# A change to a kernel

A Trainium2 kernel in Tile for eight cores. Each change is traced through the code before it is run; then its result is given, and at the end why.

## The inputs

From the reference program:

~~~python
D_MODEL = 1024
BATCH = 1
SEQ = 2048
DEPTH = 1
MIX_WIDTH = D_MODEL
ATT_WIDTH = MIX_WIDTH // 2
CONV_WIDTH = MIX_WIDTH - ATT_WIDTH
ATT_HEADS = 4
ATT_DH = ATT_WIDTH // (2 * ATT_HEADS)
ATT_VH = 2 * ATT_DH
CONV_GROUPS = 8
CONV_K = 3
D_FF = ((8 * D_MODEL // 3 + 255) // 256) * 256
N_BUCKETS = 32
MAX_DISTANCE = 128
Q_BLOCK = 128
EPS = 1e-6
IN_WIDTH = 3 * ATT_WIDTH + 3 * CONV_WIDTH
kernel_name = 'hybrid_diffattn_shortconv_encoder'
_drawn_inputs = setup_float32
def setup_float32(seed: int = 0) -> dict:
    key = jax.random.key(0)
    ks = jax.random.split(key, 20)
    f32 = jnp.float32
    nrm = lambda k, shape, scale: jax.random.normal(k, shape, f32) * scale
    return {
        'x': jax.random.normal(ks[0], (BATCH, SEQ, D_MODEL), f32),
        'norm_mix_g': 1.0 + nrm(ks[1], (DEPTH, D_MODEL), 0.02),
        'w_in': nrm(ks[2], (DEPTH, D_MODEL, IN_WIDTH), D_MODEL ** -0.5),
        'lambda_q1': nrm(ks[3], (DEPTH, ATT_DH), 0.1),
        'lambda_k1': nrm(ks[4], (DEPTH, ATT_DH), 0.1),
        'lambda_q2': nrm(ks[5], (DEPTH, ATT_DH), 0.1),
        'lambda_k2': nrm(ks[6], (DEPTH, ATT_DH), 0.1),
        'subln_g': 1.0 + nrm(ks[7], (DEPTH, ATT_VH), 0.02),
        'rel_bias': nrm(ks[8], (N_BUCKETS, ATT_HEADS), 0.5),
        'conv_w': nrm(ks[9], (DEPTH, CONV_K, CONV_WIDTH), CONV_K ** -0.5),
        'w_out': nrm(ks[10], (DEPTH, MIX_WIDTH, D_MODEL), MIX_WIDTH ** -0.5),
        'norm_ffn_g': 1.0 + nrm(ks[11], (DEPTH, D_MODEL), 0.02),
        'w_gate': nrm(ks[12], (DEPTH, D_MODEL, D_FF), D_MODEL ** -0.5),
        'w_up': nrm(ks[13], (DEPTH, D_MODEL, D_FF), D_MODEL ** -0.5),
        'w_down': nrm(ks[14], (DEPTH, D_FF, D_MODEL), D_FF ** -0.5),
        'final_g': 1.0 + nrm(ks[15], (D_MODEL,), 0.02),
    }
def setup_float32(seed=0):
    import zlib
    import numpy as np
    out = dict(_drawn_inputs(seed))
    spreads = {}
    factors = {'lambda_q1': 4.691,
     'lambda_k1': 3.414,
     'lambda_q2': 8.0,
     'subln_g': 5.848,
     'norm_ffn_g': 4.87,
     'final_g': 2.859}
    for name, (base, spread) in spreads.items():
        noise = np.random.default_rng([zlib.crc32(name.encode()), seed]).standard_normal(out[name].shape)
        drawn = base * np.exp(spread * noise) if base else spread * noise
        out[name] = __import__('jax').numpy.asarray(drawn.astype(out[name].dtype))
    for name, factor in factors.items():
        out[name] = (out[name] * factor).astype(out[name].dtype)
    return out
def setup_inputs():
    return {k: jnp.asarray(v).astype(jnp.bfloat16) for k, v in setup_float32(0).items()}
~~~

## The kernel

This version passes the check below. Parts that the changes do not touch are left out, as marked.

~~~python
import math
from contextlib import ExitStack
import numpy as np
import ml_dtypes
import concourse.bass as bass
import concourse.tile as tile
from concourse import mybir
from concourse.bass_isa import ReduceOp
from concourse.libnrt import PhysicalAddress, get_dma_mask_from_physical, logical_to_physical_core_id
F32 = mybir.dt.float32
BF = mybir.dt.bfloat16
ACT = mybir.ActivationFunctionType
OP = mybir.AluOpType
AX = mybir.AxisListType
ET = mybir.EngineType
D, S, R = 1024, 2048, 256
H, NF, DFF = 4, 22, 2816
EPS = 1e-6
VP = 130
VO, QO, NO, CW = R, R + 2 * VP, 2 * R + 2 * VP, 2 * R + 2 * VP + 4
SAFE = 56.0
EVERY = [list(range(8))]
def input_shard_spec():
    return {"x": (None, ("core_a", "core_b", "hbm"), None)}
def _bucket(rel):
    n_half, max_exact = 16, 8
    ret = np.where(rel > 0, n_half, 0).astype(np.int32)
    n = np.abs(rel).astype(np.int32)
    nf = np.maximum(n, 1).astype(np.float32)
    large = max_exact + (
        np.log(nf / np.float32(max_exact)) / np.float32(math.log(128 / max_exact)) * np.float32(n_half - max_exact)
    ).astype(np.int32)
    large = np.minimum(large, n_half - 1)
    return ret + np.where(n < max_exact, n, large)
def _tables():
# ... lines 36 to 39 left out
    for p in range(8):
        for a in range(2):
            first = p // 4 * 4 + 2 * a
            per_core[p, :, a * 8 : a * 8 + 8] = (np.arange(8) < first)[None, :]
            per_core[p, :, 16 + a] = first > 0
            per_core[p, :, 18 + a] = first + 2 < 8
# ... lines 46 to 49 left out
def kernel(tc, ins, outs):
    nc = tc.nc
    out = outs[0][:]
    ins = {k: v[:] for k, v in ins.items()}
    onehot_np, per_core_np = _tables()
    onehot_d = nc.inline_tensor(onehot_np.astype(ml_dtypes.bfloat16), name="onehot")
    core_d = nc.inline_tensor(per_core_np, name="percore")
    ident_d = nc.inline_tensor(np.eye(128, dtype=np.float32).astype(ml_dtypes.bfloat16), name="ident")
    scratch = nc.dram_tensor("bias_rows", [128, 512], BF)
    x = ins["x"][0]
    w_in, w_out = ins["w_in"][0], ins["w_out"][0]
    w_gate, w_up, w_down = ins["w_gate"][0], ins["w_up"][0], ins["w_down"][0]
    with ExitStack() as st:
        cp = st.enter_context(tc.sbuf_pool(name="const", bufs=1))
        wp = st.enter_context(tc.sbuf_pool(name="wts", bufs=10))
        ps = st.enter_context(tc.psum_pool(name="ps", bufs=3))
        sa = ExitStack()
        ap = sa.enter_context(tc.sbuf_pool(name="attn", bufs=1))
        wk = sa.enter_context(tc.sbuf_pool(name="work", bufs=2))
        st.enter_context(tc.manual_schedule(engines={ET.PE, ET.Activation, ET.DVE}))
        x_sb = cp.tile([128, 2, D], BF, name="x_sb")
        core = cp.tile([128, 32], F32, name="core")
        ident = cp.tile([128, 128], BF, name="ident")
        vec = ap.tile([32, 128], BF, name="vec")
        relb = cp.tile([32, 1], BF, name="relb")
        far = cp.tile([128, 2], BF, name="far")
        onehot = ap.tile([32, 512], BF, name="onehot")
        relrow = cp.tile([1, 32], BF, name="relrow")
        lam_v = ap.tile([128, 4, 64], BF, name="lam_v")
        fg = cp.tile([128, D], BF, name="fg")
        wi = w_in.rearrange("(t p) n -> p t n", p=128)
        w_k = wp.tile([128, 8, 512], BF, name="w", tag="w")
        for rt in range(2):
            nc.sync.dma_start(out=x_sb[:, rt, :], in_=x[rt * 128 : (rt + 1) * 128, :])
        nc.sync.dma_start(out=ident[:], in_=ident_d[:])
        nc.sync.dma_start(out=vec[0:8, :], in_=ins["norm_mix_g"][0].rearrange("(t p) -> t p", p=128))
        for i in range(2):
            nc.sync.dma_start(out=w_k[:, :, i * 256 : (i + 1) * 256], in_=wi[:, :, 512 + i * 256 : 768 + i * 256])
        def big():
            return ps.tile([128, 2, 512], F32, name="s", tag="s")
        def bank(i):
            return ps.tile([128, 512], F32, name=f"acc{i}", tag=f"acc{i}", bufs=1)
        warm = wk.tile([128, 512], BF, name="warm", tag="sg")
        nc.vector.memset(warm[:], 0.0)
        def busy(n):
            wps = big()[:, 0, :]
            for _ in range(n):
                nc.tensor.matmul(wps, warm[:, 0:128], warm[:], start=True, stop=True)
        busy(9)
        pid = nc.partition_id()
        head = pid % 4
        base = (pid // 4) * 4
        def load_w(src):
            t = wp.tile([128, 8, 512], BF, name="w", tag="w")
            nc.sync.dma_start(out=t[:, :, : src.shape[-1]], in_=src)
            return t
        nc.sync.dma_start(out=core[:], in_=core_d[bass.ds(pid, 1), :, :].rearrange("o p f -> (o p) f"))
        nc.sync.dma_start(out=relb[:], in_=ins["rel_bias"][:, bass.ds(head, 1)])
        nc.sync.dma_start(out=onehot[:], in_=onehot_d[:])
        w_q = load_w(wi[:, :, 0:512])
        nc.sync.dma_start(out=vec[8:16, :], in_=ins["norm_ffn_g"][0].rearrange("(t p) -> t p", p=128))
        nc.sync.dma_start(out=vec[16:28, :], in_=ins["conv_w"][0].rearrange("k (t p) -> (k t) p", p=128))
        nc.sync.dma_start(out=vec[28:29, :], in_=ins["subln_g"])
        w_v = load_w(wi[:, :, 1024:1536])
        mhalf = cp.tile([128, 2], F32, name="mhalf")
        nc.gpsimd.memset(mhalf[:], -0.5)
        ones = cp.tile([128, 1], BF, name="ones")
        nc.gpsimd.memset(ones[:], 1.0)
        euler = cp.tile([128, 1], F32, name="euler")
        nc.gpsimd.memset(euler[:], math.e)
        def rstd_of(dst, a, b, p=128):
            m = wk.tile([128, 1], F32, name="m", tag="m", bufs=4)
            nc.vector.scalar_tensor_tensor(out=m[:p, :], in0=a, scalar=EPS, in1=b, op0=OP.add, op1=OP.add)
            return nc.gpsimd.tensor_tensor(out=dst, in0=m[:p, :], in1=mhalf[:p, 0:1], op=OP.pow)
        def root(a, b):
            m = wk.tile([128, 2], F32, name="m2", tag="m2", bufs=4)
            nc.vector.scalar_tensor_tensor(out=m[:, 0:1], in0=a, scalar=EPS, in1=b, op0=OP.add, op1=OP.add)
            nc.scalar.activation(m[:, 1:2], m[:, 0:1], ACT.Sqrt)
            return m[:, 1:2]
        def rstd_act(dst, a, b):
            return nc.vector.reciprocal(dst, root(a, b))
        def sq_act(src, acc_out, n=D):
            s_ = wk.tile([128, 512], BF, name="sqa", tag="sqa", bufs=1)
            nc.scalar.activation(s_[: src.shape[0], : src.shape[1]], src, ACT.Square, scale=n**-0.5, accum_out=acc_out)
        def sq_dve(src, acc_out, n=D):
            s_ = wk.tile([128, 512], BF, name="sqd", tag="sqd")
            nc.vector.scalar_tensor_tensor(
                out=s_[: src.shape[0], : src.shape[1]], in0=src, scalar=1.0 / n, in1=src, op0=OP.mult, op1=OP.mult,
                accum_out=acc_out,
            )
        ss = cp.tile([128, 3, 2], F32, name="ss")
        rstd = cp.tile([128, 4], F32, name="rstd")
        u = wk.tile([128, 2, D], BF, name="u", tag="P")
        uT = ap.tile([128, 8, R + 2], BF, name="uT")
        gm = cp.tile([128, 32], F32, name="gm")
        def norm_sums(rt):
            sq_act(x_sb[:, rt, 0:512], ss[:, rt, 0:1])
            sq_dve(x_sb[:, rt, 512:1024], ss[:, rt, 1:2])
        def norm_root(rt):
            return root(ss[:, rt, 0:1], ss[:, rt, 1:2])
        def norm_T(rt):
            nc.vector.tensor_scalar_mul(u[:, rt, :], x_sb[:, rt, :], rstd[:, rt : rt + 1])
            tp = [ps.tile([128, 4, 128], BF, name="tp", tag=tag, bufs=b) for tag, b in (("s", None), (f"acc{rt}", 1))]
            for t in range(8):
                nc.tensor.transpose(tp[t // 4][:, t % 4, :], u[:, rt, t * 128 : (t + 1) * 128], ident[:])
            return tp
        def norm_g(rt, tp):
            cols = slice(1 + rt * 128, 1 + (rt + 1) * 128)
            nc.vector.tensor_tensor(
                out=uT[:, 0:4, cols], in0=tp[0][:], in1=gm[:, 0:4].unsqueeze(2).to_broadcast([128, 4, 128]), op=OP.mult
            )
            for t in range(4):
                nc.scalar.mul(uT[:, 4 + t, cols], tp[1][:, t, :], gm[:, 4 + t : 5 + t])
        vps = ps.tile([128, 32], BF, name="vps", tag="s")
        nc.scalar.activation(rstd[:, 3:4], warm[:, 0:1], ACT.Sqrt)
        norm_sums(0)
        m0 = norm_root(0)
        norm_sums(1)
        nc.vector.reciprocal(rstd[:, 0:1], m0)
        nc.tensor.transpose(vps[:, 0:8], vec[0:8, :], ident[0:8, 0:8])
        tps = [norm_T(0)]
        last_pow = nc.vector.reciprocal(rstd[:, 1:2], norm_root(1))
        nc.vector.tensor_copy(out=gm[:, 0:8], in_=vps[:, 0:8])
        busy(1)
        tps.append(norm_T(1))
        busy(1)
        norm_g(0, tps[0])
        norm_g(1, tps[1])
        def after_norms(ins_, first=last_pow):
            tc.add_manual_dep(
                ins_.ins, first.ins.name,
                mybir.DependencyInfo(mybir.DependencyClass.Sync, mybir.DependencyReason.DATA), reason="norms first",
            )
        for dst, src in (
            (far[:, 0:1], ins["rel_bias"][15:16, bass.ds(head, 1)].to_broadcast([128, 1])),
            (far[:, 1:2], ins["rel_bias"][31:32, bass.ds(head, 1)].to_broadcast([128, 1])),
            (relrow[:], ins["rel_bias"][:, bass.ds(head, 1)].rearrange("b o -> o b")),
        ):
            after_norms(nc.gpsimd.dma_start(out=dst, in_=src))
        for i, n in enumerate(("lambda_q1", "lambda_k1", "lambda_q2", "lambda_k2")):
            after_norms(nc.gpsimd.dma_start(out=lam_v[:, i, :], in_=ins[n].to_broadcast([128, 64])))
        kv = wk.tile([128, 8, CW], BF, name="kv", tag="P")
        kva = ap.tile([128, 8, CW], BF, name="kva")
        edge = cp.tile([128, 16], BF, name="edge")
        edges_in = cp.tile([128, 8, 16], BF, name="edges_in")
        deal = ExitStack()
        cc = deal.enter_context(
            tc.collective(replica_groups=EVERY, shared_outs=[edges_in[:], kva[:]], sems=2)
        )
        edged = nc.vector.tensor_copy(out=edge[:].rearrange("p (e t) -> p t e", e=2), in_=uT[:, :, 1 : R + 1 : R - 1])
        inc = cc.remote_dma_broadcast_einops(
            edges_in[:], edge[:], remote_sem=cc.sems[0], repeat="R p f -> S p R f"
        )
        cc.wait_inc(cc.sems[0], inc, acquire=[edges_in[:]])
        def gate(dma, trigger):
            tc.add_manual_dep(
                dma.ins, trigger.name,
                mybir.DependencyInfo(mybir.DependencyClass.Sync, mybir.DependencyReason.DATA), reason="behind the exchange",
            )
        ks = kv[:].rearrange("p (d h) f -> p d h f", d=2)
        for k in range(2):
            after_norms(nc.gpsimd.memset(kv[:, :, VO + k * VP + 128 : VO + (k + 1) * VP], 1.0))
        pk = [bank(0), bank(1)]
        for rt in range(2):
            for h in range(H):
                for t in range(8):
                    nc.tensor.matmul(
                        pk[rt][:, h * 128 : (h + 1) * 128], w_k[:, t, h * 128 : (h + 1) * 128],
                        uT[:, t, 1 + rt * 128 : 129 + rt * 128], start=t == 0, stop=t == 7,
                    )
            if rt == 0:
                rows = ap.tile([128, 512], BF, name="rows")
                p_ = big()[:, 0, :]
                nc.tensor.matmul(p_, relb[:].to_broadcast([32, 128]), onehot[:], start=True, stop=True)
                nc.vector.tensor_copy(out=rows[:, 0:256], in_=p_[:, 0:256])
                nc.scalar.copy(out=rows[:, 256:512], in_=p_[:, 256:512])
                W = ap.tile([128, 384], BF, name="W")
                nc.sync.dma_start(out=scratch[:], in_=rows[:])
                w_cg = wp.tile([128, 8, 512], BF, name="w", tag="w")
                gate(nc.sync.dma_start(out=w_cg[:], in_=wi[:, :, 2048:2560]), edged.ins)
                nc.sync.dma_start(out=W[:], in_=bass.AP(scratch, 127, [[511, 128], [1, 384]]))
                w_hv = load_w(wi[:, :, 2560:3072])
            for d, eng in ((0, nc.scalar.copy), (1, nc.vector.tensor_copy)):
                eng(out=ks[:, d, :, rt * 128 : (rt + 1) * 128], in_=pk[rt][:].rearrange("p (h r) -> p h r", h=H))
        for hp in range(2):
            if hp == 1:
                vps = ps.tile([128, 32], BF, name="vps2", tag="acc0", bufs=1)
                nc.tensor.transpose(vps[:, 0:29], vec[0:29, :], ident[0:29, 0:29])
                nc.vector.tensor_copy(out=gm[:, 8:29], in_=vps[:, 8:29])
            p_ = big()
            for i in range(2):
                h = hp * 2 + i
                for t in range(8):
                    nc.tensor.matmul(
                        p_[:, i, 0:R], w_q[:, t, h * 128 : (h + 1) * 128], uT[:, t, 1 : R + 1], start=t == 0, stop=t == 7
                    )
            for d, eng in ((0, nc.scalar.mul), (1, nc.vector.tensor_scalar_mul)):
                eng(ks[:, d, hp * 2 : hp * 2 + 2, QO : QO + R], p_[:, :, 0:R], 0.125)
        for col, rank, e, mask in ((0, (pid + 7) % 8, 1, 20), (R + 1, (pid + 1) % 8, 0, 23)):
            nc.vector.tensor_scalar_mul(
                uT[:, :, col : col + 1], edges_in[:, bass.ds(rank, 1), e * 8 : e * 8 + 8].rearrange("p o t -> p t o"),
                core[:, mask : mask + 1],
            )
        oa = [ap.tile([128, 8, 128], F32, name=f"oa{rt}") for rt in range(2)]
        sqs = oa[0][:].rearrange("p s r -> p (s r)").bitcast(BF).rearrange("p (j h r) -> p j h r", j=2, h=H)
        for j, o_ in ((0, 0), (1, QO)):
            squared = nc.gpsimd.tensor_tensor(
                out=sqs[:, j], in0=ks[:, 0, :, o_ : o_ + R], in1=ks[:, 0, :, o_ : o_ + R], op=OP.mult
            )
        for rt in range(2):
            col = VO + rt * VP
            for h, eng in ((2, nc.vector.tensor_copy), (0, nc.scalar.copy)):
                p_ = bank(h // 2) if rt else big()[:, 0, :]
                for t in range(8):
                    nc.tensor.matmul(
                        p_[:, 0:256], uT[:, t, 1 + rt * 128 : 129 + rt * 128], w_v[:, t, h * 128 : (h + 2) * 128],
                        start=t == 0, stop=t == 7,
                    )
                eng(
                    out=ks[:, :, h : h + 2, col : col + 128],
                    in_=p_[:, 0:256].rearrange("p (h e) -> p h e", h=2).unsqueeze(1).to_broadcast([128, 2, 2, 128]),
                )
        norms = ps.tile([128, H, 2, 2], F32, name="norms", tag="s")
        for h in range(H):
            for j in range(2):
                for rt in range(2):
                    nc.tensor.matmul(
                        norms[:, h, j, rt : rt + 1], sqs[:, j, h, rt * 128 : (rt + 1) * 128], ones[:], start=True, stop=True
                    )
        nc.vector.tensor_copy(
            out=ks[:, :, :, NO : NO + 4].rearrange("p d h (j t) -> p d h j t", j=2),
            in_=norms[:].unsqueeze(1).to_broadcast([128, 2, H, 2, 2]),
        )
        fb = cp.tile([128, 2], F32, name="fb")
        dfar = cp.tile([128, 1], F32, name="dfar")
        nb = cp.tile([128, 5], F32, name="nb")
        farb = cp.tile([128, 16], F32, name="farb")
        lc = cp.tile([128, 1], F32, name="lc")
        farx = cp.tile([128, 8], F32, name="farx")
        vs = cp.tile([128, 4], BF, name="vs")
        nc.vector.tensor_copy(out=fb[:], in_=far[:])
        nc.vector.tensor_sub(dfar[:], fb[:, 0:1], fb[:, 1:2])
        nc.vector.tensor_scalar(
            out=farb[:], in0=core[:, 0:16], scalar1=dfar[:], scalar2=fb[:, 1:2], op0=OP.mult, op1=OP.add
        )
        nc.vector.tensor_sub(farx[:], farb[:, 8:16], farb[:, 0:8])
        nc.vector.tensor_scalar_mul(nb[:, 4:5], fb[:, 1:2], -1.0)
        for i, col in ((0, 0), (2, 1)):
            nc.vector.tensor_scalar(
                out=nb[:, i : i + 2], in0=core[:, 16 + i : 18 + i], scalar1=fb[:, col : col + 1], scalar2=-1.0,
                op0=OP.mult, op1=OP.mult,
            )
        lp = wk.tile([128, 2, 64], F32, name="lp", tag="an")
        ls = cp.tile([128, 2], F32, name="ls")
        nlam = cp.tile([128, 1], F32, name="nlam")
# ... lines 305 to 307 left out
        lim = cp.tile([1, 2], F32, name="lim")
        nc.vector.tensor_reduce(out=lim[:, 0:1], in_=relrow[:], axis=AX.X, op=OP.max)
        nc.vector.tensor_reduce(out=lim[:, 1:2], in_=relrow[:], axis=AX.X, op=OP.min)
        nc.vector.scalar_tensor_tensor(
            out=lim[:, 0:1], in0=lim[:, 1:2], scalar=-1.0, in1=lim[:, 0:1], op0=OP.mult, op1=OP.max
        )
        nc.vector.tensor_scalar(out=lim[:, 0:1], in0=lim[:, 0:1], scalar1=-2.0, scalar2=SAFE, op0=OP.mult, op1=OP.add)
        nc.vector.tensor_scalar_max(lim[:, 0:1], lim[:, 0:1], 0.0)
        nc.vector.tensor_mul(lim[:, 1:2], lim[:, 0:1], lim[:, 0:1])
        nc.vector.tensor_scalar_mul(gm[:, 29:30], gm[:, 28:29], 0.8)
        inc = cc.remote_dma_broadcast_einops(kva[:], kv[:], remote_sem=cc.sems[1], rearrange="R p S f -> S p R f")
        cc.wait_inc(cc.sems[1], inc, acquire=[kva[:]])
        deal.close()
        trigger = cc.last_trigger.ins
        w_bg = wp.tile([128, 8, 512], BF, name="w", tag="w")
        gate(nc.sync.dma_start(out=w_bg[:], in_=wi[:, :, 1536:2048]), trigger)
# ... lines 324 to 328 left out
        def load_ffn(i):
            sl = slice(i * 512, min(DFF, (i + 1) * 512))
            w_g.append(load_w(wgr[:, :, sl]))
            w_u.append(load_w(wur[:, :, sl]))
        for i in range(3):
            load_ffn(i)
        def load_rest(trigger):
            t = wp.tile([128, 8, 512], BF, name="w", tag="w")
            gate(nc.sync.dma_start(out=t[:], in_=wgr[:, :, 1536:2048]), trigger)
            w_g.append(t)
            w_u.append(load_w(wur[:, :, 1536:2048]))
            for i in range(4, 6):
                load_ffn(i)
            wdr = w_down.rearrange("(t p) n -> p t n", p=128)
            for i in range(6):
                t = wp.tile([128, 4, D], BF, name="w", tag="w")
                n = min(4, NF - 4 * i)
                nc.sync.dma_start(out=t[:, :n, :], in_=wdr[:, 4 * i : 4 * i + n, :])
                w_d.append(t)
        gate(nc.gpsimd.dma_start(out=fg[:], in_=ins["final_g"].unsqueeze(0).to_broadcast([128, D])), trigger)
        nc.scalar.activation(ls[:], ls[:], ACT.Exp)
        nc.scalar.activation(lc[:], dfar[:], ACT.Exp)
# ... lines 351 to 353 left out
        expW = ap.tile([128, 384], BF, name="expW")
        EP = ap.tile([128, 2, 128], BF, name="EP")
        EN = ap.tile([128, 2, 128], BF, name="EN")
        mixT = cp.tile([128, 8, R], BF, name="mixT")
        c4x = cp.tile([128, 8, R], F32, name="c4x", tag="x1")
        c4 = c4x[:, 0:4, :]
        def conv_mm(ct, halves=(0, 1), p_=None, ts=range(8)):
            p_ = p_ or big()
            for half in halves:
                for t in ts:
                    nc.tensor.matmul(
                        p_[:, half, 0 : R + 2], (w_cg, w_hv)[half][:, t, ct * 128 : (ct + 1) * 128], uT[:, t, :],
                        start=t == 0, stop=t == 7,
                    )
            return p_
        def conv_gate(p_):
            cg = wk.tile([128, R + 2], F32, name="cg", tag="cg")
            nc.scalar.copy(out=cg[:], in_=p_[:, 0, 0 : R + 2])
            return cg
        def conv_prod(cg, p_):
            g_ = wk.tile([128, R + 2], F32, name="g_", tag="g_", bufs=3)
            nc.vector.tensor_mul(g_[:], cg[:], p_[:, 1, 0 : R + 2])
            return g_
        def conv_taps(ct, g_):
            nc.vector.tensor_scalar_mul(c4[:, ct, :], g_[:, 0:R], gm[:, 16 + ct : 17 + ct])
            for k in (1, 2):
                nc.vector.scalar_tensor_tensor(
                    out=c4[:, ct, :], in0=g_[:, k : k + R], scalar=gm[:, 16 + 4 * k + ct : 17 + 4 * k + ct],
                    in1=c4[:, ct, :], op0=OP.mult, op1=OP.add,
                )
        cv = [conv_mm(0)]
        conv_taps(0, conv_prod(conv_gate(cv[0]), cv[0]))
        nc.scalar.activation(expW[:], W[:], ACT.Exp, bias=nb[:, 4:5])
        for a in range(2):
            nc.scalar.activation(EP[:, a, :], W[:, 256:384], ACT.Exp, bias=nb[:, a : a + 1], scale=core[:, 16 + a : 17 + a])
            nc.scalar.activation(EN[:, a, :], W[:, 0:128], ACT.Exp, bias=nb[:, 2 + a : 3 + a], scale=core[:, 18 + a : 19 + a])
        cv.append(conv_mm(1))
        g1 = conv_prod(conv_gate(cv[1]), cv[1])
        cv.append(conv_mm(2, (0,)))
        conv_mm(2, (1,), cv[2], range(4))
        n8 = cp.tile([128, 2], BF, name="n8")
# ... lines 395 to 397 left out
        nmx = ps.tile([1, 2, 128], F32, name="nmx", tag="acc0", bufs=1)
        for j in range(2):
            nc.tensor.matmul(nmx[:, j, :], n8[:, j : j + 1], ident[:], start=True, stop=True)
        conv_mm(2, (1,), cv[2], range(4, 8))
        most = cp.tile([1, 3], F32, name="most")
        safe = cp.tile([1, 1], mybir.dt.int32, name="safe")
# ... lines 404 to 406 left out
        qT = ap.tile([128, 2, 4, 128], BF, name="qT")
# ... lines 408 to 411 left out
        g2 = conv_prod(conv_gate(cv[2]), cv[2])
        cv.append(conv_mm(3, (0,)))
        ok = nc.values_load(safe[:], engines=[ET.PE, ET.DVE, ET.Pool], min_val=0, max_val=1)
        conv_mm(3, (1,), cv[3])
        cg3 = conv_gate(cv[3])
        ot = [ap.tile([128, 8, 128], F32, name=f"ot{rt}") for rt in range(2)]
        for rt in range(2):
            after_norms(nc.gpsimd.memset(ot[rt][:], 0.0), squared)
        def guarded():
            banks = [bank(0), bank(1)]
            S2 = [wk.tile([128, 4, 2, 512], F32, name="S2", tag="P") for _ in range(2)]
            ea = oa[0]
            pbuf = oa[1][:].rearrange("p s r -> p (s r)").bitcast(BF).rearrange("p (i c k) -> p i c k", i=2, c=2)
            mx = wk.tile([128, 2, 256], F32, name="mx", tag="oz")
            zs = wk.tile([128, 2, 256], F32, name="zs", tag="oz")
            ed = wk.tile([128, 128], F32, name="ed", tag="sqa", bufs=1)
            o2 = wk.tile([128, 256], F32, name="o2", tag="o")
            r2 = wk.tile([128, 256], F32, name="r2", tag="o")
            for rt in range(2):
                for sl in range(2):
                    for kt in range(2):
                        for m in range(2):
                            b = 2 * sl + kt - 2 * m - rt
                            dst = ea[:, sl * 4 + kt * 2 + m, :]
                            if abs(b) <= 1:
                                nc.gpsimd.tensor_scalar(
                                    out=dst, in0=W[:, (1 - b) * 128 : (2 - b) * 128], scalar1=fb[:, 1:2], scalar2=None,
                                    op0=OP.subtract,
                                )
                            elif b < 0:
                                nc.gpsimd.tensor_copy(out=dst, in_=dfar[:].to_broadcast([128, 128]))
                            else:
                                nc.gpsimd.memset(dst, 0.0)
                for a in range(2):
                    w0, col, i = (256, 16 + a, a) if rt == 0 else (0, 18 + a, 2 + a)
                    nc.gpsimd.tensor_scalar(
                        out=ed[:], in0=W[:, w0 : w0 + 128], scalar1=core[:, col : col + 1], scalar2=nb[:, i : i + 1],
                        op0=OP.mult, op1=OP.add,
                    )
                    for r in range(8):
                        for kt in range(2):
                            for c in range(2):
                                nc.tensor.matmul(
                                    banks[c][:, kt * R : (kt + 1) * R],
                                    kva[c * 64 : (c + 1) * 64, r, kt * 128 : (kt + 1) * 128],
# ... lines 457 to 463 left out
                    for h in range(2):
                        for c in range(2):
                            own = S2[h][:, 2 * a : 2 * a + 2, c, :]
                            nc.vector.scalar_tensor_tensor(
                                out=own, in0=ea[:].rearrange("p (s f) r -> p s (f r)", s=2),
                                scalar=core[:, 21 + h : 22 + h], in1=own, op0=OP.mult, op1=OP.add,
                            )
                        t = (4 * h + 2 * a + (7 if rt == 0 else 2)) % 8
                        edge = S2[t // 4][:, t % 4, :, 256:384] if rt == 0 else S2[t // 4][:, t % 4, :, 128:256]
                        nc.vector.scalar_tensor_tensor(
                            out=edge, in0=ed[:].unsqueeze(1).to_broadcast([128, 2, 128]), scalar=core[:, 21 + h : 22 + h],
                            in1=edge, op0=OP.mult, op1=OP.add,
                        )
                    def over_keys(dst, op, red):
                        for h in range(2):
                            for c in range(2):
                                nc.vector.tensor_reduce(
                                    out=(dst if h == 0 else zs if dst is mx else mx)[:, c, :],
                                    in_=S2[h][:, :, c, :].rearrange("p r (k q) -> p q r k", k=2), axis=AX.XY, op=op,
                                )
                        nc.vector.tensor_tensor(out=dst[:], in0=mx[:], in1=zs[:], op=op)
                        other = zs if dst is mx else mx
                        nc.gpsimd.partition_all_reduce(other[:], dst[:], 128, red)
                        return other
                    top = over_keys(mx, OP.max, ReduceOp.max)
                    for h in range(2):
                        for kt in range(2):
                            part = S2[h][:, :, :, kt * 256 : (kt + 1) * 256]
                            nc.gpsimd.tensor_tensor(
                                out=part, in0=part, in1=top[:].unsqueeze(1).to_broadcast([128, 4, 2, 256]), op=OP.subtract
                            )
                        flat = S2[h][:].rearrange("p r c k -> p (r c k)")
                        nc.gpsimd.tensor_tensor(out=flat, in0=euler[:].to_broadcast([128, 4096]), in1=flat, op=OP.pow)
                    tot = over_keys(mx, OP.add, ReduceOp.add)
                    op_ = banks[0]
                    for r in range(8):
                        pb = pbuf[:, r % 2]
                        nc.gpsimd.tensor_copy(out=pb, in_=S2[r // 4][:, r % 4])
                        for kt in range(2):
                            nc.tensor.matmul(
                                op_[:].rearrange("p (c q) -> p c q", c=2), kva[:, r, VO + kt * VP : VO + kt * VP + 128],
                                pb[:, :, kt * 256 : (kt + 1) * 256], start=r == 0 and kt == 0, stop=r == 7 and kt == 1,
                            )
                    nc.vector.reciprocal(tot[:], tot[:])
                    nc.vector.tensor_tensor(out=mx[:], in0=op_[:].rearrange("p (c q) -> p c q", c=2), in1=tot[:], op=OP.mult)
                    nc.vector.scalar_tensor_tensor(
                        out=o2[:], in0=mx[:, 1, :], scalar=nlam[:, 0:1], in1=mx[:, 0, :], op0=OP.mult, op1=OP.add
                    )
                    nc.vector.tensor_mul(mx[:, 0, :], o2[:], o2[:])
                    nc.gpsimd.partition_all_reduce(r2[:], mx[:, 0, :], 128, ReduceOp.add)
                    nc.vector.tensor_scalar(out=r2[:], in0=r2[:], scalar1=1.0 / 128, scalar2=EPS, op0=OP.mult, op1=OP.add)
                    nc.gpsimd.tensor_tensor(out=r2[:], in0=r2[:], in1=mhalf[:, 0:1].to_broadcast([128, 256]), op=OP.pow)
                    nc.vector.tensor_mul(o2[:], o2[:], r2[:])
                    nc.vector.tensor_scalar_mul(
                        ot[rt][:, bass.ds(base + 2 * a, 2), :], o2[:].rearrange("p (m r) -> p m r", m=2), gm[:, 29:30]
                    )
            for kt in range(2):
# ... lines 521 to 525 left out
        E = [
            ap.tile([128, 2, 2, 2, 2, 128], BF, name="E")[:],
# ... lines 528 to 533 left out
        edges = [
            ap.tile([128, 2, 2, 128], BF, name="EPh", tag="rows"),
            ap.tile([128, 2, 2, 128], BF, name="ENh", tag="onehot"),
        ]
        def for_half(h, dst, src):
            nc.gpsimd.tensor_scalar(
                out=dst, in0=src, scalar1=core[:, 21 + h : 22 + h], scalar2=core[:, 22 - h : 23 - h], op0=OP.mult, op1=OP.add
            )
        for rt in range(2):
            for h in range(2):
                for sl in range(2):
                    for kt in range(2):
                        for m in range(2):
                            b = 2 * sl + kt - 2 * m - rt
                            if b <= 1:
                                src = expW[:, (1 - b) * 128 : (2 - b) * 128] if b >= -1 else lc[:].to_broadcast([128, 128])
                                for_half(h, E[h][:, rt, sl, kt, m, :], src)
            for h in range(2):
                for_half(h, edges[rt][:, h], (EP, EN)[rt][:])
        def scale_left():
            nc.vector.tensor_tensor(
                out=kva[:, 0:4, VO : VO + 2 * VP], in0=kva[:, 0:4, VO : VO + 2 * VP],
                in1=vs[:].unsqueeze(2).to_broadcast([128, 4, 2 * VP]), op=OP.mult,
            )
        def scores(rt, a, r, P):
            s_ = big()
            for kt in range(2):
                for c in range(2):
                    nc.tensor.matmul(
                        s_[:, c, kt * R : (kt + 1) * R],
                        kva[c * 64 : (c + 1) * 64, r, kt * 128 : (kt + 1) * 128],
# ... lines 565 to 567 left out
                    )
            if a == 1 and r % 4 < 2:
                nc.scalar.activation(P[:, r, :, :], s_[:], ACT.Exp, bias=farx[:, r : r + 1])
            else:
                nc.scalar.activation(P[:, r, :, :], s_[:], ACT.Exp)
        def near_own(rt, a, h, P):
            own = P[:, 4 * h + 2 * a : 4 * h + 2 * a + 2, :, :]
            e = E[h][:, rt].rearrange("p s k m r -> p s (k m r)").unsqueeze(2).to_broadcast([128, 2, 2, 512])
            nc.vector.tensor_tensor(out=own, in0=own, in1=e, op=OP.mult)
        def near_edge(rt, a, h, P):
            t = edge_slot(rt, a, h)
            edge = P[:, t, :, 256:384] if rt == 0 else P[:, t, :, 128:256]
            nc.vector.tensor_tensor(
                out=edge, in0=edge, in1=edges[rt][:, h, a, :].unsqueeze(1).to_broadcast([128, 2, 128]), op=OP.mult
            )
        def edge_slot(rt, a, h):
            return (4 * h + 2 * a + (7 if rt == 0 else 2)) % 8
        def slots(rt, a):
            first = [4 * h + 2 * a + i for h in range(2) for i in range(2)] + [edge_slot(rt, a, h) for h in range(2)]
            return first + [r for r in range(8) if r not in first]
        def values(i, r, m, P, acc):
            for kt in range(2):
                first, last = i == 0 and kt == 0, i == 7 and kt == 1
                for c in range(2):
                    nc.tensor.matmul(
                        acc[m][:, c * 129 : (c + 1) * 129],
                        P[:, r, c, kt * R + m * 128 : kt * R + (m + 1) * 128],
                        kva[:, r, VO + kt * VP : VO + kt * VP + 129],
                        start=first and c == 0,
                        stop=last,
                        skip_group_check=True,
                    )
        def evac(acc):
            oz = wk.tile([128, 2, 2, 129], F32, name="oz", tag="oz")
            for m in range(2):
                nc.vector.tensor_copy(out=oz[:, m], in_=acc[m][:, 0:258].rearrange("p (c e) -> p c e", c=2))
            return [oz[:, m] for m in range(2)]
        def combine(ozs):
            n = len(ozs)
            z = wk.tile([128, 2, 2], F32, name="z", tag="z")
            o = wk.tile([128, 2, 128], F32, name="o", tag="o")
            so = wk.tile([128, 2], F32, name="so", tag="so")
            so2 = wk.tile([128, 2], F32, name="so2", tag="so2")
# ... lines 611 to 613 left out
            for m, oz in enumerate(ozs):
                nc.vector.tensor_scalar_mul(o[:, m, :], oz[:, 0, 0:128], z[:, m, 0:1])
                nc.vector.scalar_tensor_tensor(
                    out=o[:, m, :], in0=oz[:, 1, 0:128], scalar=z[:, m, 1:2], in1=o[:, m, :], op0=OP.mult, op1=OP.add
                )
                sq_dve(o[:, m, :], so[:, m : m + 1], n=128)
# ... lines 620 to 622 left out
        def normed(res):
            an = wk.tile([128, 2, 128], BF, name="an", tag="an")
            for m, (o, r_) in enumerate(res):
                nc.vector.tensor_scalar_mul(an[:, m, :], o, r_)
            return an
        def to_out(rt, a, an, tag="s"):
            tp = ps.tile([128, 2, 128], BF, name="tpa", tag=tag, bufs=None if tag == "s" else 1)
            for m in range(2):
                nc.tensor.transpose(tp[:, m, :], an[:, m, :], ident[:])
            dst = ot[rt][:, bass.ds(base + 2 * a, 2), :]
            nc.vector.scalar_tensor_tensor(
                out=dst, in0=tp[:], scalar=gm[:, 29:30], in1=dst, op0=OP.mult, op1=OP.add
            )
        swap_scope = ExitStack()
        swap = swap_scope.enter_context(
            tc.collective(replica_groups=EVERY, shared_outs=[oa[0][:], oa[1][:]], sems=2)
        )
        def exchange(rt):
            inc = swap.remote_dma_broadcast_einops(
                oa[rt][:], ot[rt][:], remote_sem=swap.sems[rt], rearrange="R p S f -> S p R f"
            )
            swap.wait_inc(swap.sems[rt], inc, acquire=[oa[rt][:]])
        def receive(rt):
            nc.vector.tensor_copy(out=mixT[:, 0:4, rt * 128 : (rt + 1) * 128], in_=oa[rt][:, bass.ds(base, 4), :])
        passes = [(0, 0), (0, 1), (1, 0), (1, 1)]
        Pp = resp = None
        bgp = [bank(0), bank(1)]
        for n, (rt, a) in enumerate(passes):
            P = wk.tile([128, 8, 2, 512], BF, name="P", tag="P")
            acc = None
            for g in range(4):
                for r in slots(rt, a)[2 * g : 2 * g + 2]:
                    scores(rt, a, r, P)
                    if n == 0 and r == 0:
                        g3 = conv_prod(cg3, cv[3])
                        conv_taps(1, g1)
# ... lines 659 to 661 left out
                if n == 0:
                    for ct in ((), (0,), (1, 2), (3,))[g]:
                        for t in range(8):
                            nc.tensor.matmul(
                                bgp[ct // 2][:, ct % 2 * R : (ct % 2 + 1) * R], w_bg[:, t, ct * 128 : (ct + 1) * 128],
                                uT[:, t, 1 : R + 1], start=t == 0, stop=t == 7,
                            )
                else:
                    if g == 0:
                        acc = [bank(0), bank(1)]
                    for m in range(2):
                        for i in (2 * g, 2 * g + 1):
                            values(i, slots(*passes[n - 1])[i], m, Pp, acc)
                    if g == 2 and resp is not None:
                        to_out(*passes[n - 2], an)
                        if n == 3:
                            exchange(0)
                            load_rest(swap.last_trigger.ins)
                if g == 1 and resp is not None:
                    an = normed(resp)
                if g < 2:
                    near_own(rt, a, g, P)
                if g == 2 and n > 0:
                    for h in range(2):
                        near_edge(rt, a, h, P)
            if n == 0:
                bgs = wk.tile([128, 512], BF, name="bgs", tag="oz")
# ... lines 689 to 694 left out
                for h in range(2):
                    near_edge(rt, a, h, P)
            else:
                oz = evac(acc)
                if n == 3:
# ... lines 700 to 702 left out
        x1 = cp.tile([128, 2, D], F32, name="x1", tag="x1")
        zT = cp.tile([128, 8, R], BF, name="zT")
        hid = cp.tile([128, NF, R], BF, name="hid")
        po = [None, None]
        nc.scalar.activation(lc[:], mhalf[:, 0:1], ACT.Silu)
        def proj(rt, es, first, last):
            if first:
                po[rt] = big()
            for n in range(2):
                for i, e in enumerate(es):
                    nc.tensor.matmul(
                        po[rt][:, n, :], mixT[:, e, rt * 128 : (rt + 1) * 128], w_o[n][:, e, :],
                        start=first and i == 0, stop=last and i == len(es) - 1,
                    )
        def residual_sum(rt):
            for n in range(2):
                sl = slice(n * 512, (n + 1) * 512)
                nc.vector.tensor_tensor(out=x1[:, rt, sl], in0=po[rt][:, n, :], in1=x_sb[:, rt, sl], op=OP.add)
                sq_act(x1[:, rt, sl], ss[:, rt, n : n + 1])
        def residual_norm(rt):
            rstd_of(rstd[:, rt : rt + 1], ss[:, rt, 0:1], ss[:, rt, 1:2])
        def scale(rt):
            u2 = wk.tile([128, D], BF, name="u2", tag="P")
            nc.vector.tensor_scalar_mul(u2[:, 0:512], x1[:, rt, 0:512], rstd[:, rt : rt + 1])
            nc.scalar.mul(u2[:, 512:1024], x1[:, rt, 512:1024], rstd[:, rt : rt + 1])
            return u2
        def turn(u2):
            tp = ps.tile([128, 8, 128], BF, name="tp2", tag="s")
            for t in range(8):
                nc.tensor.transpose(tp[:, t, :], u2[:, t * 128 : (t + 1) * 128], ident[:])
            return tp
        def gain(rt, tp):
            for a in (0, 4):
                nc.vector.tensor_tensor(
                    out=zT[:, a : a + 4, rt * 128 : (rt + 1) * 128],
                    in0=tp[:, a : a + 4, :],
                    in1=gm[:, 8 + a : 12 + a].unsqueeze(2).to_broadcast([128, 4, 128]),
                    op=OP.mult,
                )
        def ffn_mm(fs, c0, c1):
            n, w = len(fs), c1 - c0
            p_ = big()
            for half, wl in ((0, w_g), (1, w_u)):
                for i, f in enumerate(fs):
                    w_, o_ = wl[f // 4], (f % 4) * 128
                    for t in range(8):
                        nc.tensor.matmul(
                            p_[:, half, i * w : (i + 1) * w], w_[:, t, o_ : o_ + 128], zT[:, t, c0:c1],
                            start=t == 0, stop=t == 7,
                        )
            return p_, fs, c0, c1
        def glu(args):
            p_, fs, c0, c1 = args
            n, w = len(fs), c1 - c0
            sg = wk.tile([128, 512], BF, name="sg", tag="sg")
            nc.scalar.activation(sg[:, 0 : n * w], p_[:, 0, 0 : n * w], ACT.Silu)
            nc.vector.tensor_tensor(
                out=hid[:, fs[0] : fs[0] + n, c0:c1], in0=sg[:, 0 : n * w].rearrange("p (a b) -> p a b", a=n),
                in1=p_[:, 1, 0 : n * w].rearrange("p (a b) -> p a b", a=n), op=OP.mult,
            )
        def early(f):
            return ffn_mm((f, f + 1), 0, 128)
        def values_all(m, half):
            for i in range(4 * half, 4 * half + 4):
                values(i, slots(1, 1)[i], m, Pp, acc)
        acc = [bank(0), bank(1)]
# ... lines 769 to 781 left out
        tp = turn(u2)
# ... lines 783 to 807 left out
        tp = turn(u2)
# ... lines 809 to 813 left out
        sa.close()
        wk = st.enter_context(tc.sbuf_pool(name="work2", bufs=2, reuse_waits="tile"))
        for f in range(16, NF, 2):
            glu(ffn_mm((f, f + 1), 0, R))
        og = out[0].rearrange("(r t p) d -> t p r d", r=8, t=2)
        cuts = [(0, 512, 1024), (0, 512, 832, 1024)]
        got = [wk.tile([128, 8, D], BF, name=f"got{rt}", bufs=1) for rt in range(2)]
        gots = [wk.tile([128, 8, 1], F32, name=f"gots{rt}", bufs=1) for rt in range(2)]
        send = [wk.tile([128, D], BF, name=f"send{rt}", bufs=1) for rt in range(2)]
        sends = [wk.tile([128, 1], F32, name=f"sends{rt}", bufs=1) for rt in range(2)]
        full = [wk.tile([128, 8, D], BF, name=f"full{rt}", bufs=1) for rt in range(2)]
        pieces = []
        for rt in range(2):
# ... lines 827 to 835 left out
        def to_rank0():
# ... lines 837 to 839 left out
            for arm in tc.SwitchCoreId([ET.Pool], n=128):
# ... lines 841 to 846 left out
                if rank == 0:
                    gather.wait_entry_barrier(synchronizes=[dst_])
                    gather.wait_inc(gather.sems[k], sum(bin(m).count("1") for m in masks[1:]), acquire=[dst_])
                else:
                    gather.remote_dma(
# ... lines 852 to 854 left out
        def finish_all(rt):
            with tc.If(pid == 0):
                runs = [(0, 1, 0, D), (1, 2, 0, 512), (1, 2, 512, D), (2, 3, 0, D), (3, 4, 0, D), (4, 6, 0, D), (6, 8, 0, D)]
                for i, (a, b, lo, hi) in enumerate(runs):
                    for r in range(a, b):
                        data, by = (send[rt], sends[rt][:]) if r == 0 else (got[rt][:, r, :], gots[rt][:, r, :])
                        nc.vector.tensor_scalar_mul(full[rt][:, r, lo:hi], data[:, lo:hi], by)
                    (nc.scalar, nc.sync)[i % 2].dma_start(out=og[rt][:, a:b, lo:hi], in_=full[rt][:, a:b, lo:hi])
        lc2 = wk.tile([128, 1], F32, name="lc2", bufs=1)
        nc.scalar.activation(lc2[:], mhalf[:, 1:2], ACT.Sqrt, scale=-1.0)
        sq4 = wk.tile([128, 4], F32, name="sq4", bufs=1)
        for rt in range(2):
            x2 = wk.tile([128, D], F32, name="x2", tag="x2")
# ... lines 868 to 888 left out
~~~

## The check

Each version is built for the chip and then run in the instruction-level simulator with its race detector on. The run must end, and the outputs must be finite and agree with the reference within bounds. A version can fail by a data race, a semaphore race, a deadlock, NaN or inf, wrong values, a read of memory that it has not written, or a refusal by the build. The simulator fills memory that was never written with NaN and refuses most reads of bytes that still belong to an earlier tile. Tile gives a tile its slot at its first write; tiles of one tag take their slots in the order in which the code first writes them, while other ready work may be reordered; a deadlock over slots is found when the kernel is built. The race detector takes semaphore waits and drains, with what follows from them, as order. Queue order serves between TensorE's matmuls and transposes, except in the row-tile case below; on another engine it does not order a compute instruction's write after an earlier compute instruction's read, whatever the distance. It also counts as data races, when nothing orders them, two engines on one PSUM bank and 32-partition quadrant, reads included; two matmuls from different row tiles of one tiling mode into one bank and quadrant; and two Pool instructions in which different Q7 cores both read or both write the same 16 partitions, the cores being counted from each operand's start partition. A wait on an engine's compute instruction covers its earlier compute instructions. Most reads of SBUF or PSUM bytes last written under another tensor's name are refused, padding included.

## Change 1, to the kernel above

~~~diff
--- before.py
+++ after.py
@@ -147,19 +147,23 @@
             sq_dve(x_sb[:, rt, 512:1024], ss[:, rt, 1:2])
         def norm_root(rt):
             return root(ss[:, rt, 0:1], ss[:, rt, 1:2])
+        def norm_u(rt):
+            nc.vector.tensor_scalar_mul(u[:, rt, :], x_sb[:, rt, :], rstd[:, rt : rt + 1])
         def norm_T(rt):
-            nc.vector.tensor_scalar_mul(u[:, rt, :], x_sb[:, rt, :], rstd[:, rt : rt + 1])
-            tp = [ps.tile([128, 4, 128], BF, name="tp", tag=tag, bufs=b) for tag, b in (("s", None), (f"acc{rt}", 1))]
+            tp = [
+                ps.tile([128, n, 128], BF, name="tp", tag=tag, bufs=b)
+                for n, tag, b in ((5, "s", None), (3, "acc1", 1) if rt == 0 else (3, "s", None))
+            ]
             for t in range(8):
-                nc.tensor.transpose(tp[t // 4][:, t % 4, :], u[:, rt, t * 128 : (t + 1) * 128], ident[:])
+                nc.tensor.transpose(tp[t // 5][:, t % 5, :], u[:, rt, t * 128 : (t + 1) * 128], ident[:])
             return tp
         def norm_g(rt, tp):
             cols = slice(1 + rt * 128, 1 + (rt + 1) * 128)
             nc.vector.tensor_tensor(
-                out=uT[:, 0:4, cols], in0=tp[0][:], in1=gm[:, 0:4].unsqueeze(2).to_broadcast([128, 4, 128]), op=OP.mult
-            )
-            for t in range(4):
-                nc.scalar.mul(uT[:, 4 + t, cols], tp[1][:, t, :], gm[:, 4 + t : 5 + t])
+                out=uT[:, 0:5, cols], in0=tp[0][:], in1=gm[:, 0:5].unsqueeze(2).to_broadcast([128, 5, 128]), op=OP.mult
+            )
+            for t in range(3):
+                nc.scalar.mul(uT[:, 5 + t, cols], tp[1][:, t, :], gm[:, 5 + t : 6 + t])
         vps = ps.tile([128, 32], BF, name="vps", tag="s")
         nc.scalar.activation(rstd[:, 3:4], warm[:, 0:1], ACT.Sqrt)
         norm_sums(0)
@@ -167,14 +171,13 @@
         norm_sums(1)
         nc.vector.reciprocal(rstd[:, 0:1], m0)
         nc.tensor.transpose(vps[:, 0:8], vec[0:8, :], ident[0:8, 0:8])
-        tps = [norm_T(0)]
+        norm_u(0)
+        tp = norm_T(0)
         last_pow = nc.vector.reciprocal(rstd[:, 1:2], norm_root(1))
         nc.vector.tensor_copy(out=gm[:, 0:8], in_=vps[:, 0:8])
         busy(1)
-        tps.append(norm_T(1))
-        busy(1)
-        norm_g(0, tps[0])
-        norm_g(1, tps[1])
+        norm_g(0, tp)
+        norm_u(1)
         def after_norms(ins_, first=last_pow):
             tc.add_manual_dep(
                 ins_.ins, first.ins.name,
@@ -196,11 +199,6 @@
         cc = deal.enter_context(
             tc.collective(replica_groups=EVERY, shared_outs=[edges_in[:], kva[:]], sems=2)
         )
-        edged = nc.vector.tensor_copy(out=edge[:].rearrange("p (e t) -> p t e", e=2), in_=uT[:, :, 1 : R + 1 : R - 1])
-        inc = cc.remote_dma_broadcast_einops(
-            edges_in[:], edge[:], remote_sem=cc.sems[0], repeat="R p f -> S p R f"
-        )
-        cc.wait_inc(cc.sems[0], inc, acquire=[edges_in[:]])
         def gate(dma, trigger):
             tc.add_manual_dep(
                 dma.ins, trigger.name,
@@ -212,12 +210,19 @@
         pk = [bank(0), bank(1)]
         for rt in range(2):
             for h in range(H):
+                if rt == 0 and h == 2:
+                    norm_g(1, norm_T(1))
                 for t in range(8):
                     nc.tensor.matmul(
                         pk[rt][:, h * 128 : (h + 1) * 128], w_k[:, t, h * 128 : (h + 1) * 128],
                         uT[:, t, 1 + rt * 128 : 129 + rt * 128], start=t == 0, stop=t == 7,
                     )
             if rt == 0:
+                edged = nc.vector.tensor_copy(out=edge[:].rearrange("p (e t) -> p t e", e=2), in_=uT[:, :, 1 : R + 1 : R - 1])
+                inc = cc.remote_dma_broadcast_einops(
+                    edges_in[:], edge[:], remote_sem=cc.sems[0], repeat="R p f -> S p R f"
+                )
+                cc.wait_inc(cc.sems[0], inc, acquire=[edges_in[:]])
                 rows = ap.tile([128, 512], BF, name="rows")
                 p_ = big()[:, 0, :]
                 nc.tensor.matmul(p_, relb[:].to_broadcast([32, 128]), onehot[:], start=True, stop=True)
~~~

### Trace

1. Diff, hunk by hunk.
   - `norm_u(rt)` takes over the scaling line (DVE, writes `u[:, rt, :]`).
   - `norm_T` splits 5+3 instead of 4+4. rt 0 uses tags `s` and `acc1`; rt 1 uses `s` twice.
   - `norm_g` has DVE do blocks 0..4 of `uT` and ScalarE blocks 5..7.
   - The prologue calls `norm_u(0)`, `norm_T(0)`, one `busy(1)`, `norm_g(0, tp)`, `norm_u(1)`; the second `busy(1)` and the early `norm_T(1)`/`norm_g(1)` go.
   - The edge copy, broadcast and `cc.wait_inc(cc.sems[0], ...)` leave their place after the collective is opened.
   - In the key loop, `norm_g(1, norm_T(1))` is issued at rt 0, h 2; the edge block returns after h 3 of rt 0.

2. Python shapes. The tuple is `((5, "s", None), (3, "acc1", 1) if rt == 0 else (3, "s", None))`; the conditional binds to the second element only, so both cases give two triples. t = 0 gives tp[0][0], t = 4 gives tp[0][4], t = 5 gives tp[1][0], t = 7 gives tp[1][2]. Eight blocks fill 5 + 3 exactly, with no unwritten slice. `norm_g` reads `tp[0][:]` as [128,5,128] against `gm[:, 0:5]` broadcast, then `tp[1]` 0..2 with `gm` columns 5, 6, 7. All eight `uT` blocks are written.

3. PSUM sizes. Five blocks are 5·128·2 = 1280 bytes and three are 768, both under one 2 KiB bank. Tag `s` stays at its 2-bank maximum: 3·2 + 1 + 1 = 8 banks. Each bf16 transpose starts at a multiple of 256 bytes and has an even run, so the paired-slot write the Trainium skill describes under PSUM lands correctly.

4. Slots of tag `s`, in first-write order, if they rotate: busy(9) A, vps B, tp0 C, busy(1) A, tp1a B, tp1b C, relb's `p_` A. Does any reuse close a cycle, as PE, ScalarE and DVE keep written order?
   - tp1a needs vps released, by the DVE copy `gm[:, 0:8]`. That copy precedes `norm_g(0)` and waits only on the vps transpose, long issued.
   - tp1b needs tp0 released, by the DVE multiply of `norm_g(0, tp)`. This needs only the transposes of `norm_T(0)` and `gm`, both earlier on PE and DVE.
   - `p_` needs the busy tile, which no engine reads.
   Every release precedes its waiter. If the allocator picks another free slot, the same releases still come from earlier instructions.

5. Tags `acc0` and `acc1`. acc1 holds tp[1] of rt 0, then `pk[1]`. `pk[1]` is first written at rt 1, after ScalarE's three multiplies in `norm_g(0)`; those depend on earlier transposes and `gm`. acc0 now starts with `pk[0]`, then takes `vps2` after the key copies. First-write order within each tag agrees with code order, and bufs=1 is met.

6. Bank conflicts. While ScalarE reads acc1, PE may write `pk[0]` in acc0: other banks. tp1a is read by DVE and tp1b by ScalarE, from different `s` slots, while PE writes acc0. For rt 0 the two readers also have separate banks. The PSUM page makes two engines on one bank and quadrant at once a collision; no new pair that may run at the same time shares a bank.

7. Accumulation in `pk[0]`. h 1 ends with `stop=t == 7` before the eight transposes of `norm_T(1)`, and h 2 begins afterwards with `start=t == 0`. Could the transposes clear bits of an open group? They target `s` slots rather than acc0, and no group is open between h 1 and h 2.

8. `uT` order. h 0 and h 1 read columns 1..128, written by `norm_g(0)` on DVE and ScalarE, both issued earlier. `norm_g(1)` writes 129..256, disjoint from what h 0..3 of rt 0 read. If the tracker were coarse for that tile, the writes would wait for h 0/h 1 and h 2 would wait for the writes; all of those run forward. rt 1 reads 129..256 after `norm_g(1)`, with a data dependency Tile sees.

9. `u` and DVE order. DVE runs `norm_u(0)`, reciprocal for rstd 1, the `gm` copy, `norm_g(0)`, `norm_u(1)`, then the DVE part of `norm_g(1)`. `norm_u(1)` reads `rstd[:, 1:2]`, written earlier on the same queue; Tile adds the semaphore, since the VectorE page says the DRAIN after every DVE op does not make a same-engine read-after-write safe. `norm_T(1)` reads `u[:, 1, :]`, written before it. Does moving that write upset tag `P`? The first write of `u` is still `norm_u(0)`; `kv` follows as the second of two slots, and `u` is released after `norm_T(1)`.

10. Cross-engine cycle around h 2. PE needs `w_k` (SP loads queued early) and `uT` columns of rt 0; then tp1a waits for DVE's earlier `gm` copy and tp1b for DVE's earlier `norm_g(0)`; the transposes wait for `norm_u(1)`, which needs no PE result after `norm_T(0)`. DVE's `norm_g(1)` then waits for PE, and PE's h 2 need not wait for it. No cycle.

11. Moved edge block. `edged` reads `uT[:, :, 1 : R + 1 : R - 1]`, columns 1 and 256. Column 1 comes from `norm_g(0)`, column 256 from `norm_g(1)`; both precede it in the code, as h 2 comes before the end of the h loop. `edged` is assigned before its use in `gate(..., edged.ins)` for `w_cg`. That gate stalls SP until `edged`, which needs `w_k`, `core`-independent norms and no later SP load. No SP deadlock.

12. Semaphores of the exchange. The sequence broadcast on `cc.sems[0]`, `cc.wait_inc(cc.sems[0], ...)`, then broadcast on `cc.sems[1]` is kept, inside the same `deal` scope. `edges_in` is read by DVE only in the column loop after the q projection, behind the acquire. The Pool memset of `kv` now comes ahead of the broadcast in the code; it depends on `last_pow` and touches neither `edge` nor `edges_in`. Every core issues the block identically, so if the wait holds an engine it waits on peers' `edged`, which needs nothing from the exchange.

13. Row tiles. relb's `p_` (32 contraction rows) takes slot A after a 128-row busy(1) matmul with no reader. Was that pair present before? Old order: busy(9) A, vps B, tp0 C, busy A, tp1 B, busy C, `p_` A, again after busy(1). The new order gives it the same predecessor in A. In addition the slot hand-over is a Tile release on that busy matmul. A full-array pass and a 32-row pass are also not two row tiles of one tiling mode. The printed lines show no conflict.

14. Values. Block 4 moves from a ScalarE multiply to a DVE multiply, both fp32 inside with bf16 out. Dropping `busy(1)` alters only warmth. The left-out lines are not touched.

15. Weighing. No fault was met. The riskiest new access is tp1b taking a third `s` slot while `pk[0]` is half done; it is closed by `norm_g(0, tp)`, issued before the key loop, which frees tp0. The edge read of column 256 is closed by `norm_g(1, norm_T(1))` at h 2. The forecast is that the version passes.

Verdict before the run: it passes the check (chance of passing: 91 in 100).

### Result

The version passed the check.

## Why change 1 passed

A near version deadlocked:

~~~text
concourse.bass_interp.DeadlockException: Deadlock detected!
Tile tp_241 (needed by I-247, InstMatmult from kernel.py::157) is waiting for a slot of tag 'acc0' of pool 'ps' (bufs=1); all of that tag's slots are held by acc0_222.
If the tiles on a line above must be live at the same time, raise bufs= for their tag or give some of them another tag.
Core 0, ins I-248, InstMatmult from kernel.py::157 deadlocked waiting for instruction I-247, InstMatmult from kernel.py::157 to start in instruction I-248
Core 0, ins I-249, InstMatmult from kernel.py::157 deadlocked waiting for instruction I-247, InstMatmult from kernel.py::157 to start in instruction I-249
[cut]
~~~

From that version to this one:

~~~diff
--- before.py
+++ after.py
@@ -152,5 +152,6 @@
         def norm_T(rt):
             tp = [
-                ps.tile([128, n, 128], BF, name="tp", tag=tag, bufs=b) for n, tag, b in ((5, "s", None), (3, f"acc{1 - rt}", 1))
+                ps.tile([128, n, 128], BF, name="tp", tag=tag, bufs=b)
+                for n, tag, b in ((5, "s", None), (3, "acc1", 1) if rt == 0 else (3, "s", None))
             ]
             for t in range(8):
~~~

The easy break is the slot of the second transpose tile of `norm_T(1)`. That call now runs at `if rt == 0 and h == 2:`, when `pk[0] = bank(0)` already holds tag `acc0`, which has `bufs=1`. `pk[0]` is released only after the key copies `eng(out=ks[:, d, ...], in_=pk[rt]...)`. Those copies read all four heads, so they need the matmuls of h 2 and h 3, which PE issues behind the transposes.

The line `(3, "acc1", 1) if rt == 0 else (3, "s", None)` keeps rt 1 off `acc0`. It takes an `s` slot instead; the earlier holders of that tag are released by instructions issued before the key loop, the DVE multiply in `norm_g(0, tp)` among them.

The near version's tag `f"acc{1 - rt}"` gives `acc0` for rt 1. Its message says so: `tp_241` waits for a slot of `acc0`, held by `acc0_222` (`pk[0]`, the only `bank(0)` tile written by then), and I-248 and I-249 wait for I-247. The deciding rule comes from the code and the message: a one-slot tag cannot be taken by a tile whose writers precede, on an engine that `tc.manual_schedule` keeps in written order, the work that the holder's release needs. For rt 0 both versions use `acc1`, whose next tile `pk[1]` comes only after ScalarE has read it.

On a chip. No chip run of this version is shown, and a pass in the simulator leaves that open.

The trace in hindsight. The forecast was right. Steps 4 and 5 decided it: step 4 finds that the `s` slots are released by earlier instructions, and step 5 leaves `acc0` to `pk[0]` and then `vps2`. No step on which the verdict rests is false. Step 13 counts the Tile release on the busy matmul as a further guard; the other reasons of that step stand too. Recounted: 5 + 3 blocks, 1280 and 768 bytes, 3·2 + 1 + 1 = 8 banks, and the first-write order of the `s` tiles all hold. Step 12 left open whether the wait holds an engine; `cc.wait_inc` executes nothing by default, and later accesses of `edges_in` wait. The pass settles, for the checker, the doubts about the interleaved transposes in step 7 and the row tiles in step 13. No step relied on left-out lines.

To carry over. When a transpose or other PSUM tile is moved into the middle of an accumulation loop, check that its tag is not the one-slot tag of the open accumulator, whose release needs matmuls queued behind the moved work. Check too that the slot it does take is freed by instructions issued earlier.
